# A change to a kernel

A Trainium2 kernel in raw Bass. Each change is traced through the code before it is run; then its result is given, and at the end why.

## The inputs

From the reference program:

~~~python
D_MODEL = 1024
BATCH = 1
SEQ = 128
DEPTH = 2
DEC_BATCH = 1
DEC_SEQ = 256
PAST_LEN = 128
GRID_W = 64
HEAD_DIM = 64
N_Q_HEADS = 8
N_KV_HEADS = 2
GROUP = N_Q_HEADS // N_KV_HEADS
ATT_W = N_Q_HEADS * HEAD_DIM
KV_W = N_KV_HEADS * HEAD_DIM
N_FREQ = HEAD_DIM // 4
ROPE_THETA = 10000.0
CONV_W = 512
POOL_W = 512
POOL_SIZES = (2, 4, 8, 16)
POOL_GROUPS = 4
POOL_GC = POOL_W // POOL_GROUPS
N_BRANCH = 4
BRANCH_W = 512
D_FF = -(-(8 * D_MODEL) // (3 * 256)) * 256
BLOCK = 128
WINDOW = 128
EPS = 1e-6
NEG = -1e30
kernel_name = "hybrid_diffusion_prefix_trunk_step"
_drawn_inputs = setup_inputs
def setup_inputs(seed: int = 0) -> dict:
    key = jax.random.key(seed)
    ks = jax.random.split(key, 32)
    n = lambda k, s, sc: jax.random.normal(k, s, jnp.float32) * sc
    n_in = 2 * ATT_W + 4 * KV_W + 3 * CONV_W + POOL_W + N_BRANCH * D_MODEL
    cshape = (DEC_BATCH, DEPTH, PAST_LEN, N_KV_HEADS, HEAD_DIM)
    return {
        'x_prompt': n(ks[0], (BATCH, SEQ, D_MODEL), 1.0),
        'x_sample': n(ks[1], (DEC_BATCH, DEC_SEQ, D_MODEL), 1.0),
        'cache_k_attn': n(ks[2], cshape, 1.0),
        'cache_v_attn': n(ks[3], cshape, 1.0),
        'cache_k_win': n(ks[4], cshape, 1.0),
        'cache_v_win': n(ks[5], cshape, 1.0),
        'c': n(ks[6], (DEC_BATCH, D_MODEL), 1.0),
        'c_ctx': n(ks[7], (D_MODEL,), 1.0),
        'w_mod': n(ks[8], (DEPTH, D_MODEL, 6 * D_MODEL), 0.5 * D_MODEL ** -0.5),
        'b_mod': n(ks[9], (DEPTH, 6 * D_MODEL), 0.01),
        'g_mix': 1.0 + n(ks[10], (DEPTH, D_MODEL), 0.02),
        'g_ffn': 1.0 + n(ks[11], (DEPTH, D_MODEL), 0.02),
        'w_in': n(ks[12], (DEPTH, D_MODEL, n_in), D_MODEL ** -0.5),
        'gq_attn': 1.0 + n(ks[13], (DEPTH, HEAD_DIM), 0.02),
        'gk_attn': 1.0 + n(ks[14], (DEPTH, HEAD_DIM), 0.02),
        'gq_win': 1.0 + n(ks[15], (DEPTH, HEAD_DIM), 0.02),
        'gk_win': 1.0 + n(ks[16], (DEPTH, HEAD_DIM), 0.02),
        'sink_win': n(ks[17], (DEPTH, N_Q_HEADS), 0.5),
        'conv_w': n(ks[18], (DEPTH, 3, CONV_W), 3 ** -0.5),
        'pool_w': n(ks[19], (DEPTH, POOL_GROUPS, POOL_GC, POOL_GC), POOL_GC ** -0.5),
        'pool_scale': 1.0 + n(ks[20], (DEPTH, POOL_W), 0.1),
        'w_branch': n(ks[21], (DEPTH, N_BRANCH, BRANCH_W, D_MODEL), BRANCH_W ** -0.5),
        'w_out': n(ks[22], (DEPTH, D_MODEL, D_MODEL), D_MODEL ** -0.5),
        'w_gate_up': n(ks[23], (DEPTH, D_MODEL, 2 * D_FF), D_MODEL ** -0.5),
        'w_down': n(ks[24], (DEPTH, D_FF, D_MODEL), D_FF ** -0.5),
    }
def setup_inputs(seed=0):
    import zlib
    import numpy as np
    out = dict(_drawn_inputs(seed))
    spreads = {}
    factors = {'cache_k_attn': 6.536,
     'cache_v_attn': 5.238,
     'cache_k_win': 5.266,
     'cache_v_win': 4.307,
     'b_mod': 3.164,
     'g_mix': 2.835,
     'g_ffn': 7.342,
     'gq_attn': 8.0,
     'gk_attn': 2.848,
     'gq_win': 8.0,
     'gk_win': 2.725,
     'sink_win': 8.0,
     'pool_scale': 2.87}
    for name, (base, spread) in spreads.items():
        noise = np.random.default_rng([zlib.crc32(name.encode()), seed]).standard_normal(out[name].shape)
        drawn = base * np.exp(spread * noise) if base else spread * noise
        out[name] = __import__('jax').numpy.asarray(drawn.astype(out[name].dtype))
    for name, factor in factors.items():
        out[name] = (out[name] * factor).astype(out[name].dtype)
    return out
~~~

## The kernel

This version passes the check below. Parts that the changes do not touch are left out, as marked.

~~~python
from contextlib import ExitStack
import numpy as np
import concourse.bass as bass
import concourse.mybir as mybir
P = 128
F32 = mybir.dt.float32
F32R = mybir.dt.float32r
ALU = mybir.AluOpType
ACT = mybir.ActivationFunctionType
AXX = mybir.AxisListType.X
DEPTH = 2
D = 1024
DC = D // P
T_LAT, T_CTX = 256, 128
T = T_LAT + T_CTX
TT = T // P
PAST = 128
HD = 64
NQ, NKV = 8, 2
QW, KVW = NQ * HD, NKV * HD
GRID_W = 64
N_FREQ = HD // 4
ROPE_THETA = 10000.0
CW = 512
CC = CW // P
POOL_SIZES = (2, 4, 8, 16)
D_FF = -(-(8 * D) // (3 * 256)) * 256
FC = D_FF // P
EPS = 1e-6
NEG = -1e30
SCALE = HD ** -0.5
C_QA, C_KVA = 0, QW
C_QC, C_KVC = QW + 2 * KVW, 2 * QW + 2 * KVW
C_U = 2 * QW + 4 * KVW
C_GB, C_GC, C_PV = C_U + CW, C_U + 2 * CW, C_U + 3 * CW
C_GL = C_U + 4 * CW
LOOKAHEAD = 3
RING = 4
SLAB = 2048
LAT, CTX = slice(0, T_LAT), slice(T_LAT, T)
HALF_SWAP = [i ^ N_FREQ for i in range(32)]
V_BMOD, V_GMIX, V_GFFN, V_CONV, V_PSC, V_GAIN = 0, 48, 56, 64, 76, 80
NV = 84
NVX = NV + 4
M_SH1, M_SC1, M_G1, M_SH2, M_SC2, M_G2 = range(0, 48, 8)
K_ID, K_PERM, K_HEAD, K_MEAN = 0, 128, 256, 258
NK_FIRST = 260
K_MASK, K_COS, K_SIN, K_EDGE = 260, 516, 772, 1028
NK = 1028 + 128
# ... lines 50 to 75 left out
DOTS = 34
AHEAD = ("load", "mod", "sel", "cond_next", "load_next", "dot_next", "load_tail_next")
NA = 20
def attention_step(i):
    m, r = i // 10, i % 10
    if r < 8:
        return m, [r // 2], r % 2
    return m, [2 * (r - 8), 2 * (r - 8) + 1], 2
def plan():
    units, slab_of = [], []
    def add(kind, indices, K, slab):
        slab_of.append(slab)
        for j, i in enumerate(indices):
            units.append(dict(kind=kind[j] if isinstance(kind, tuple) else kind, i=i, K=K,
                              part=j, slab=len(slab_of) - 1, shape=slab[0]))
# ... lines 91 to 96 left out
        for kind, c0 in (("u", C_U), ("gb", C_GB), ("gc", C_GC), ("pv", C_PV)):
# ... lines 98 to 117 left out
    base = {}
    for n, u in enumerate(units):
        base.setdefault(u["kind"], n)
    U = len(units)
    hooks = [[] for _ in range(U)]
# ... lines 123 to 165 left out
    AC = G0 + 32
# ... lines 167 to 173 left out
    F = base["a"]
# ... lines 175 to 177 left out
    for x in range(4):
        hooks[F + 5 + 2 * x].append(("dot_next", x))
        hooks[F + 5 + 2 * x].append(("load_next", x + 2))
    for x in range(16, 20):
        hooks[F + 5 + 2 * x].append(("dot_next", x))
        hooks[F + 5 + 2 * x].append(("load_next", x + 2))
    for x in range(20, DOTS):
        at = base["down"] + 1 + 2 * (x - 20)
        hooks[at].append(("dot_next", x))
        if x + 2 < DOTS:
            hooks[at].append(("load_next", x + 2))
    hooks[base["down"] + 4] += [("load_tail_next", x) for x in range(3)]
    last_unit = {}
    for n, u in enumerate(units):
        last_unit[u["slab"]] = n
    return units, slab_of, hooks, mid, base, last_unit
UNITS, SLABS, HOOKS, MID, BASE, LAST_UNIT = plan()
U, S = len(UNITS), len(SLABS)
N_Q, N_P, N_G = 0, BASE["u"], BASE["gate"]
N_AC, N_O = N_G + 32, BASE["out"]
N_F, N_D = BASE["a"], BASE["down"]
assert U % RING == 0 and S % RING == 0
class Signal:
    def __init__(self, sem, per_layer, before=0, step=1):
        self.sem, self.per_layer, self.before, self.step = sem, per_layer, before, step
    def __call__(self, l, k):
        return self.sem, (l * self.per_layer + (k + self.before + 1)) * self.step
class Steps:
    def __init__(self, sem, sizes, name):
        self.sem, self.sizes, self.name = sem, sizes, name
        self.offset, self.n, self.marks = 0, 0, []
    def made(self, instruction):
        instruction.then_inc(self.sem, 1)
        self.n += 1
        return self.sem, self.offset + self.n
    def enter(self, what, i):
        self.marks.append((what, self.n, self.offset))
        self.offset = self.offset + i * self.sizes.get((self.name, what), 1)
    def leave(self, times):
        what, n, offset = self.marks.pop()
        size = self.n - n
        self.sizes[(self.name, what)] = size
        self.offset, self.n = offset, n + size * times
def program(nc, io, sizes):
    with ExitStack() as ctx:
        base = (nc.sbuf_base + 63) // 64 * 64
        top = base
        def place(name, shape, dt=F32, at=None):
            nonlocal top
            size = (2 if dt == mybir.dt.bfloat16 else 4) * int(np.prod(shape[1:]))
            size = (size + 31) // 32 * 32
            if at is None:
                at, top = top, top + size
            place.end = at + size
            return nc.alloc_sbuf_tensor_at(name, shape, dt, offset=at)
        raw = place("raw", [P, RING, SLAB])
        w_hi = place("w_hi", [P, RING, DC * P], F32R)
        w_lo = place("w_lo", [P, RING, DC * P], F32R)
# ... lines 236 to 240 left out
        G = top
# ... lines 242 to 247 left out
        Z = G + 2 * 16 * T * 4
# ... lines 249 to 258 left out
        ZL = 1 + T_LAT + 1 + T_CTX + 1
        PL = 16 + T_LAT + 16 + T_CTX + 16
# ... lines 261 to 328 left out
        def psum(name, shape):
            return ctx.enter_context(nc.psum_tensor(name, shape, F32))
# ... lines 331 to 333 left out
        def signal(name, per_layer, before=0, step=1):
            return Signal(ctx.enter_context(nc.semaphore(name)), per_layer, before, step)
# ... lines 336 to 364 left out
        hi_ready = signal("hi_ready", U)
# ... lines 366 to 383 left out
        gate_ready = signal("gate_ready", 32)
        merged_hi = signal("merged_hi", 8)
        x_squared = signal("x_squared", 16, before=8)
        ff_tanh = signal("ff_tanh", FC)
        ff_hi = signal("ff_hi", FC)
        cond_tanh = signal("cond_tanh", 0)
        lo_ready = signal("lo_ready", U, before=8)
        vec_ready = signal("vec_ready", 1)
        x_ms_ready = signal("x_ms_ready", 2)
        x_normed = signal("x_normed", 16)
        h_ready = signal("h_ready", 16)
        q_ms_ready = signal("q_ms_ready", 10)
        q_mixed = signal("q_mixed", 10)
        k_ready = signal("k_ready", 2)
# ... lines 398 to 404 left out
        late_ready = signal("late_ready", 4)
# ... lines 406 to 424 left out
        ff_prod = signal("ff_prod", FC)
# ... lines 426 to 429 left out
        dve_step = ctx.enter_context(nc.semaphore("dve_step"))
# ... lines 431 to 436 left out
        pool_step = ctx.enter_context(nc.semaphore("pool_step"))
# ... lines 438 to 447 left out
        def load_vector(engine, k):
# ... lines 449 to 452 left out
            if k < 5:
                r, n, src = rows[k]
                src = src.rearrange("l a (k p) -> (a k) l p", p=P) if k == 3 else src.rearrange("l (k p) -> k l p", p=P)
                engine.dma_start(vec_raw[r:r + n, :, :], src).then_inc(vectors_in.sem, 16)
            elif k < 9:
                g = k - 5
                src = io[("gq_attn", "gk_attn", "gq_win", "gk_win")[g]].unsqueeze(1).unsqueeze(0)
                engine.dma_start(vec_raw[V_GAIN + g:V_GAIN + g + 1, :, :].rearrange("a l (r c) -> a l r c", r=2),
                                 src.broadcast_to([1, DEPTH, 2, HD])).then_inc(vectors_in.sem, 16)
            else:
                src = io["sink_win"].rearrange("l h -> (l h)").unsqueeze(0)
# ... lines 464 to 469 left out
        def start_group(k):
            return k // 2 + 4 * (k % 2)
        def start_slot(k):
            return start_w[:, k % 6, :] if k % 6 < 4 else mod_w[:, k % 6 - 4, :]
        def qk_of(i):
            if i < 2:
                return (k_hi[:, i, PAST:PAST + T], k_lo[i][:, PAST:PAST + T]), q_mix[:, i, :]
            return (q_hi[:, i - 2, :], q_lo[:, i - 2, :]), q_mix[:, 2 + i % 2, :]
        def attended(to, i):
            m, cs, t = attention_step(i)
            return to[:, 8 + 4 * m + cs[0]:9 + 4 * m + cs[-1], P * t:P * t + P]
        def attn_bank(i):
            n = len(attention_step(i)[1])
            return tr[:, 0, 512 - P * n:512].rearrange("p (c q) -> p c q", c=n)
        def sums_of(w):
            return (ps_a, ps_b)[(w.bit_length() - 2) % 2]
        def mod_index(i, it):
            return i + it * 6
        late_bank = [sc[:, 0, :], sc[:, 1, :], tr[:, 1, :], bank[:, (N_F + 3) % RING, :]]
        late_w = [mod_w[:, 0, :], mod_w[:, 1, :], late_w0[:, :], late_w1[:, :]]
        late_row = [mod_row[:, 0, :], mod_row[:, 1, :], next_row[:, 0, :], next_row[:, 1, :]]
        cond_row = nc.dram_tensor("cond_row", (2, D), F32, kind="Internal").ap()
        def run_hooks(engine, l, n, it, hook, takes, mid):
            hooks = mid + HOOKS[n]
            for what, i in hooks:
                if what not in AHEAD:
                    hook(l, what, i, it)
            following = [h for h in hooks if h[0] in takes]
            if following:
                with engine.If(l < DEPTH - 1):
                    for what, i in following:
                        hook(l, what, i, it)
        def load_chunk(engine, to, l, chunk, done):
            engine.dma_start(to, io["w_mod_t"][l, chunk].rearrange("a p k -> p (a k)")).then_inc(done, 16)
        def load_mod(engine, w, l, columns, done):
            src = io["w_mod"][l].rearrange("(k p) c -> p k c", p=P)
            to = w.rearrange("p (k c) -> p k c", k=DC)
            for k in (slice(4, 8), slice(0, 4)):
                engine.dma_start(to[:, k, :], src[:, k, columns]).then_inc(done, 16)
        def weights_of(n, to):
            u = UNITS[n]
            K, j, slot = u["K"], u["part"], u["slab"] % RING
            if u["shape"] == "pair":
                dst = to[:, n % RING, :].rearrange("p (k g c) -> p k g c", k=DC, g=2)
                return dst, raw[:, slot, :].rearrange("p (k g i c) -> p k g i c", k=DC, g=2, i=2)[:, :, :, j, :]
            dst = to[:, n % RING, 0:K * P].rearrange("p (k c) -> p k c", k=K)
            return dst, raw[:, slot, 0:K * 2 * P].rearrange("p (k c) -> p k c", k=K)[:, :, P * j:P * j + P]
        @block.sync
        def _(sp):
            def slab(l, s, it=0, per=0):
                slot = s % RING
                layer = l % DEPTH if s < 2 and not isinstance(l, int) else l
                before, wrap = (s - RING) % S, U if s < RING else 0
                sp.wait_ge(*lo_ready(l, LAST_UNIT[before] - wrap + it * (2 * per)))
                dst, done = raw[:, slot, :], slab_in[slot].sem
                def load(to, rows):
                    sp.dma_start(to, rows).then_inc(done, 16)
                def rows_of(w, c0, stride=0, K=DC, k0=0):
                    c = bass.ds(c0 + it * stride, 256) if per else slice(c0, c0 + 256)
                    to = dst[:, 0:K * 256].rearrange("p (k c) -> p k c", k=K)
                    rows = w.rearrange("(k p) c -> p k c", p=P)
                    load(to[:, 0:K // 2, :], rows[:, k0:k0 + K // 2, c])
                    load(to[:, K // 2:K, :], rows[:, k0 + K // 2:k0 + K, c])
# ... lines 533 to 551 left out
                else:
                    _, s4, k0, K = what
                    rows_of(io["w_down"][l], 256 * s4, K=K, k0=k0)
            sp.dma_start(const[:, 0:NK_FIRST], io["const"][:, 0:NK_FIRST]).then_inc(loaded.sem, 16)
            sp.dma_start(c_raw[0:DC, :], io["c"].rearrange("a (k p) -> (a k) p", p=P)).then_inc(loaded.sem, 16)
            sp.dma_start(c_raw[DC:2 * DC, :], io["c_ctx"].rearrange("(k p) -> k p", p=P)).then_inc(loaded.sem, 16)
            for k in range(10):
                load_vector(sp, k)
            for k in range(8):
# ... lines 561 to 563 left out
                if k >= 6:
                    sp.wait_ge(*start_sum(0, k - 6))
                g = start_group(k)
                load_mod(sp, start_slot(k), 0, slice(256 * g, 256 * g + 256), start_in[k % 6].sem)
            sp.dma_start(const[:, NK_FIRST:], io["const"][:, NK_FIRST:]).then_inc(loaded_all.sem, 16)
            sp.wait_ge(*cond_row_ready(0, 0))
            sp.dma_start(cond_row.rearrange("c (k p) -> (c k) p", p=P), cond_sg[:, 1, :]).then_inc(cond_stored.sem, 16)
            a0, a1 = UNITS[N_AC]["slab"], UNITS[N_O]["slab"]
            f1, d0 = UNITS[N_F + 4]["slab"], UNITS[N_D]["slab"]
            assert (a1 - a0) == 16 and (d0 - f1) == 20
            stores = UNITS[N_P + 8]["slab"]
            with sp.Fori(0, DEPTH) as l:
                for s in range(2, a0):
                    if s == stores:
                        for m, name in enumerate(("attn", "win")):
                            sp.wait_ge(*k_out_ready(l, m))
                            sp.dma_start(io["k_" + name][0, l].rearrange("t h c -> t (h c)"), k_out[:, m, :])\
                                .then_inc(kv_stored.sem, 16)
                            sp.wait_ge(*v_ready(l, m))
                            sp.dma_start(io["v_" + name][0, l].rearrange("t h c -> t (h c)"), vals[:, m, TT, :])\
                                .then_inc(kv_stored.sem, 16)
# ... lines 585 to 598 left out
            for k in range(2 * TT):
                t, half = k // 2, slice(D // 2 * (k % 2), D // 2 * (k % 2) + D // 2)
                sp.wait_ge(*result_out[k % 2](0, t))
                to = io["y_sample"][0, P * t:P * t + P, half] if t < 2 else io["y_prompt"][0, :, half]
                sp.dma_start(to, tok[:, t, half]).then_inc(y_stored.sem, 16)
            sp.wait_ge(*kv_stored(DEPTH - 1, 0))
            sp.wait_ge(*y_stored(0, 2 * TT - 1))
        @block.tensor
        def _(pe):
            def parts(n, k):
                K = UNITS[n]["K"]
                a = slice(k * P, k * P + P)
                return w_hi[:, n % RING, a], w_lo[:, n % RING, a]
            def product(out, w, r, start, stop):
                pe.matmul(out, w[1], r[0], start=start, stop=False)
                pe.matmul(out, w[0], r[1], start=False, stop=False)
                return pe.matmul(out, w[0], r[0], start=False, stop=stop)
            def right_operand(n, k, it):
# ... lines 617 to 624 left out
                if kind == "out":
                    return br_hi[:, k, :], br_lo[:, k, :]
                if kind == "down":
                    return f_hi[:, u["k0"] + k, :], f_lo[:, u["k0"] + k, :]
                return h_hi[:, k, :], h_lo[:, k, :]
            def out_bank(n):
                u = UNITS[n]
                b = (u["i"] % 4) if u["kind"] == "down" else n % RING
                return bank[:, b, 0:T]
            def unit(l, n, it=0, per=0):
                u = UNITS[n]
                pe.wait_ge(*lo_ready(l, n + it * per))
                first, last = u.get("first", True), u.get("last", True)
                for k in range(u["K"]):
                    if k == u["K"] // 2:
                        for what, i in MID[n]:
                            hook(l, what, i, it)
                    ins = product(out_bank(n), parts(n, k), right_operand(n, k, it),
                                  first and k == 0, last and k == u["K"] - 1)
                ins.then_inc(unit_done.sem, 1)
            def three_units(l, n, chunk_ready, chunks=range(DC)):
                if chunks[0] == 0:
                    for m in range(n, n + 3):
                        pe.wait_ge(*lo_ready(l, m))
                for k in chunks:
                    pe.wait_ge(*chunk_ready(k))
                    for m in range(n, n + 3):
                        ins = product(out_bank(m), parts(m, k), right_operand(m, k, 0), k == 0, k == DC - 1)
                        if k == DC - 1:
                            ins.then_inc(unit_done.sem, 1)
            def statistics(l, which):
                pe.wait_ge(*x_summed(l, 7 * which - 1))
                pe.wait_ge(*x_squared(l, 8 * which - 1))
                for t in range(TT):
                    part = slice(P * t, P * t + P)
                    pe.matmul(tr[:, 0, t:t + 1], x_acc[:, part], const[:, K_MEAN:K_MEAN + 1], start=True, stop=False)
                    ins = pe.matmul(tr[:, 0, t:t + 1], x_sq[:, 1, part], const[:, K_MEAN:K_MEAN + 1], start=False, stop=True)
                ins.then_inc(x_stat.sem, 1)
            def broadcast(l, which):
                pe.wait_ge(*x_rs_ready(l, which))
                for t in range(TT):
                    ins = pe.transpose(tr[:, 0, P * t:P * t + P], x_rs[:, t:t + 1].broadcast_to([P, P]), ident)
                ins.then_inc(x_bcast.sem, 1)
            def mod_matmul(out, w, done):
                w = w.rearrange("p (k c) -> p k c", k=DC)
                for k in range(DC):
                    j = k % 4
                    ins = pe.matmul(out[32 * j:32 * j + 32, 0:2 * P], cond[:, k, :], w[:, k, :], start=k < 4, stop=k >= 4)
                ins.then_inc(done, 1)
            def mod_turn(out, row, done):
                for y in range(2):
                    ins = pe.transpose(out[:, P * y:P * y + P], row[:, P * y:P * y + P], ident)
                ins.then_inc(done, 1)
            reader = {}
            def claim(b):
                if reader.get(b):
                    pe.wait_ge(*reader[b])
            def hook(l, what, i, it):
# ... lines 683 to 750 left out
                elif what == "attn":
# ... lines 752 to 758 left out
                    for n in range(len(cs)):
                        to = slice(512 - P * (len(cs) - n), 512 - P * (len(cs) - n) + P)
                        for b, v in enumerate(tiles):
                            for g in range(2):
                                ins = pe.matmul(tr[64 * g:64 * g + 64, 0, to], vals[:, m, v, 64 * g:64 * g + 64],
                                                prob_t[:, i % 2, g, b + n, :], start=b == 0, stop=v == tiles[-1])
                    ins.then_inc(attn_out.sem, 1)
                elif what == "pool":
                    pe.wait_ge(*pool_ready(l, i))
                    pe.wait_ge(*pw_in(l, 0))
                    n = BASE["pv"] + 8 * (i // 2) + i % 2 + 1
                    pe.wait_ge(*lo_ready(l, n + 4))
                    for to, at in ((LAT, 16), (CTX, 32 + T_LAT)):
                        ins = pe.matmul(bank[:, n % RING, to], pw[:, i, :], pin[:, i % 2, at:at + to.stop - to.start],
                                        start=True, stop=True)
                    ins.then_inc(pooled.sem, 1)
            def after(l, n, it=0):
                run_hooks(pe, l, n, it, hook, ("mod", "sel"), [])
            pe.nop().then_inc(unit_done.sem, RING)
            pe.wait_ge(*loaded(0, 2))
            pe.wait_ge(*tok_in(0, TT - 1))
# ... lines 780 to 836 left out
                def late(x):
                    pe.wait_ge(*late_in[x](l, 0))
                    if x == 3:
                        pe.wait_ge(*x_ready(l, 7))
                    mod_matmul(late_bank[x], late_w[x], late_sum.sem)
# ... lines 842 to 864 left out
                    def tail(x):
                        pe.wait_ge(*tail_in[x](0, 0))
                        mod_matmul(tail_bank[x], tail_slab[x], tail_sum.sem)
# ... lines 868 to 885 left out
        def _(act):
            def split(l, n, it=0, per=0):
                u = UNITS[n]
                s = u["slab"]
                act.wait_ge(*slab_in[s % RING](l, s // RING + it * (per // 2 // RING)))
                act.wait_ge(*unit_done(l, n - RING + it * per))
                to, src = weights_of(n, w_hi)
                act.copy(to, src).then_inc(hi_ready.sem, 1)
            def post(l, n, it=0, per=0):
                u = UNITS[n]
                kind, i = u["kind"], u["i"]
                ps = bank[:, n % RING, 0:T]
                if kind in ("out", "proj", "b", "gc"):
                    if kind == "b":
                        k = i + it * 4
                        act.wait_ge(*ff_prod(l, k))
                        c = bass.ds(k, 1) if per else slice(i, i + 1)
                        act.mul(f_hi[:, c, :].rearrange("p a t -> p (a t)"), ff_f[:, i % 2, :], 0.5).then_inc(ff_hi.sem, 1)
                    if kind == "out":
                        square(l, i)
                    return
                if kind == "down":
                    if u["last"]:
                        square(l, 8 + i)
                    return
                act.wait_ge(*unit_done(l, n + it * per))
                if kind == "norm":
                    if i >= 2:
                        act.wait_ge(*q_stat(l, i - 2))
                    act.activation(q_sq[:, i % 2, :], ps, ACT.Square)
                    if i >= 3:
                        act.wait_ge(*q_mixed(l, i - 3))
                    act.copy(q_raw[:, i % 3, :], ps).then_inc(q_copied.sem, 1)
                elif kind == "v":
                    act.copy(v_t[:, i, :], ps).then_inc(v_copied.sem, 1)
                elif kind == "u":
                    act.copy(cu[:, i % 2, :], ps).then_inc(conv_in.sem, 1)
                elif kind == "gb":
                    act.copy(cgb[:, i % 2, :], ps).then_inc(conv_in.sem, 1)
                elif kind == "pv":
                    if i == 0:
                        act.wait_ge(*pads_zeroed(l, 1))
                    if i >= 2:
                        act.wait_ge(*pooled(l, i - 2))
                    act.copy(pin[:, i % 2, 16:16 + T_LAT], ps[:, LAT])
                    act.copy(pin[:, i % 2, 32 + T_LAT:32 + T], ps[:, CTX]).then_inc(pool_in.sem, 1)
                elif kind == "gate":
                    if n == N_G:
                        act.wait_ge(*conv_ready(l, CC - 1))
                    if i >= 12:
                        act.wait_ge(*merge_done(l, i - 12 + it * 8))
                    elif i >= 4:
                        act.wait_ge(*merge_begun(l, i - 4))
                    act.activation(gate_t[:, i % 4, :], ps, ACT.Tanh, scale=0.5).then_inc(gate_ready.sem, 1)
                elif kind == "a":
                    act.activation(ff_t[:, i % 2, :], ps, ACT.Tanh, scale=0.5).then_inc(ff_tanh.sem, 1)
            def merged_chunk(l, d):
                act.wait_ge(*merge_done(l, 16 + d))
                act.mul(br_hi[:, d, :], merged[:, d, :], 0.5).then_inc(merged_hi.sem, 1)
            def square(l, k):
                act.wait_ge(*x_ready(l, k))
                if k % 8 == 1:
                    act.wait_ge(*x_stat(l, k // 8))
                else:
                    act.wait_ge(*x_summed(l, (k - 2) // 8 * 7 + (k - 2) % 8))
                act.activation(x_sq[:, k % 2, :], x[:, k % 8, :], ACT.Square).then_inc(x_squared.sem, 1)
            def hook(l, what, i, it):
# ... lines 953 to 968 left out
                elif what == "cond_next":
                    act.wait_ge(*late_ready(l, 3))
                    act.dma_start(cond_all[:, :, :].rearrange("p c k -> p (c k)"),
                                  cond_row.rearrange("c k -> (c k)").unsqueeze(0).broadcast_to([P, 2 * D])).then_inc(cond_in.sem, 16)
# ... lines 973 to 978 left out
                elif what == "load_tail_next":
                    act.wait_ge(*(ff_split(l, FC - 1) if i == 2 else unit_done(l, N_D - 1)))
                    load_mod(act, tail_slab[i], (l + 1) % DEPTH, slice(256 * (DOTS // 2 + i), 256 * (DOTS // 2 + i + 1)),
                             tail_in[i].sem)
# ... lines 983 to 991 left out
                elif what == "split":
                    act.wait_ge(*(k_ready(l, i) if i < 2 else q_mixed(l, i)))
                    to, src = qk_of(i)
                    act.copy(to[0], src).then_inc(qk_hi.sem, 1)
                elif what == "scores":
                    act.wait_ge(*max_ready(l, i))
# ... lines 998 to 1008 left out
                    if m:
                        act.activation(s_se[:, 0:2 * len(cs)], s_sd[:, 0:2 * len(cs)], ACT.Exp).then_inc(sink_exp.sem, 1)
                elif what == "probsT":
                    act.wait_ge(*probs_turned(l, i))
# ... lines 1013 to 1031 left out
            def norm(l, which, start=None):
                shift = (M_SH1, M_SH2)[which]
                for d in range(DC):
                    if which == 0 and d % 2 == 0:
                        if d and start:
                            start(d // 2)
                        act.wait_ge(*gain_ready(l, d // 2))
                    elif d == 0:
                        act.wait_ge(*gain_ready(l, 4))
                    act.wait_ge(*x_normed(l, 8 * which + d))
                    for c, part in enumerate((LAT, CTX)):
                        ins = act.activation(h_hi[:, d, part], nx[:, d % 4, part], ACT.Identity,
                                             scale=gain[:, which, d, c:c + 1], bias=modc[:, shift + d, c:c + 1])
                    ins.then_inc(h_hi_ready.sem, 1)
            def slot(l, n, it=0, per=0):
                if n + LOOKAHEAD >= U:
                    with act.If(l < DEPTH - 1):
                        split(l + 1, n + LOOKAHEAD - U)
                else:
                    split(l, n + LOOKAHEAD, it, per)
                run_hooks(act, l, n, it, hook, ("load", "mod", "cond_next", "load_next", "load_tail_next"), MID[n])
                post(l, n, it, per)
            for t in range(TT):
                rows = io["x_sample"][0, P * t:P * t + P, :] if t < 2 else io["x_prompt"][0]
                act.dma_start(tok[:, t, :], rows).then_inc(tok_in.sem, 16)
# ... lines 1057 to 1066 left out
            def start(j):
                for k in (2 * j, 2 * j + 1):
                    act.wait_ge(*start_sum(0, k))
                    if k >= 2:
                        act.wait_ge(*start_col(0, k - 2))
                    act.copy(next_row[:, k % 2, :], start_bank[k % 4][:, 0:2 * P]).then_inc(start_row_ready.sem, 1)
            start(0)
            for n in range(LOOKAHEAD):
                split(0, n)
            norm(0, 0, start)
            act.wait_ge(*cond_stored(0, 0))
            with act.Fori(0, DEPTH) as l:
                for n in range(0, N_AC):
                    slot(l, n)
# ... lines 1081 to 1083 left out
                for d in range(4, DC):
                    merged_chunk(l, d)
                for n in range(N_O, N_F):
                    slot(l, n)
                for j in range(4):
                    act.wait_ge(*late_sum(l, j))
                    act.copy(late_row[j], late_bank[j][:, 0:2 * P]).then_inc(late_row_ready.sem, 1)
                norm(l, 1)
                for n in range(N_F, N_F + 4):
                    slot(l, n)
                with act.Fori(0, 4) as it:
                    for n in range(N_F + 4, N_F + 12):
                        slot(l, n, it, 8)
                for n in range(N_F + 36, U):
                    slot(l, n)
                with act.If(l < DEPTH - 1):
                    for j in range(3):
                        act.wait_ge(*tail_sum(0, j))
                        act.copy(tail_row[j], tail_bank[j][:, 0:2 * P]).then_inc(tail_row_ready.sem, 1)
                    norm(l + 1, 0)
            for k in range(1, 2 * TT, 2):
                act.wait_ge(*turned(0, 1 + DC + 2 * DEPTH + k))
                act.copy(tok[:, k // 2, D // 2:], bank[:, k % RING, :]).then_inc(result_out[1].sem, 1)
        @block.vector
        def _(dve):
            chain = Steps(dve_step, sizes, "dve")
            def split(l, n, it=0, per=0):
                dve.wait_ge(*hi_ready(l, n + it * per))
                to, src = weights_of(n, w_lo)
                hi, _ = weights_of(n, w_hi)
                dve.tensor_tensor(to, src, hi.bitcast(F32), ALU.subtract).then_inc(lo_ready.sem, 1)
            def lo_part(to, x_, hi, scale=None):
                if scale is None:
                    return dve.tensor_tensor(to, x_, hi.bitcast(F32), ALU.subtract)
                return dve.scalar_tensor_tensor(to, x_, scale, hi.bitcast(F32), ALU.mult, ALU.subtract)
            def residual(l, n, k):
                u = UNITS[n]
                b = (u["i"] % 4) if u["kind"] == "down" else n % RING
                g = (M_G1 if k < 8 else M_G2) + k % 8
                for c, part in enumerate((LAT, CTX)):
                    xs = x[:, k % 8, part]
                    ins = dve.scalar_tensor_tensor(xs, bank[:, b, part], modc[:, g, c:c + 1], xs, ALU.mult, ALU.add)
                ins.then_inc(x_ready.sem, 1)
            def before_split(l, n, it, per):
                u = UNITS[n]
                kind, i = u["kind"], u["i"]
# ... lines 1130 to 1136 left out
                elif kind == "b":
                    dve.wait_ge(*unit_done(l, n + it * per))
                    dve.wait_ge(*ff_made[i % 2])
                    dve.tensor_tensor(ff_f[:, i % 2, :], ff_s[:, i % 2, :], ps, ALU.mult).then_inc(ff_prod.sem, 1)
                elif kind == "gc":
                    dve.wait_ge(*unit_done(l, n))
# ... lines 1143 to 1147 left out
                elif kind == "proj":
                    b, d = i // 8, i % 8
                    dve.wait_ge(*unit_done(l, n + it * per))
                    dve.wait_ge(*gate_ready(l, i + it * 8))
                    t = gate_t[:, d % 4, :]
                    if b == 0:
                        dve.scalar_tensor_tensor(merged[:, d, :], t, 1.0, ps, ALU.add, ALU.mult).then_inc(merge_begun.sem, 1)
                    else:
                        dve.scalar_tensor_tensor(t, t, 1.0, ps, ALU.add, ALU.mult).then_inc(merge_product.sem, 1)
            def after_split(l, n, it, per):
                u = UNITS[n]
                kind, i = u["kind"], u["i"]
# ... lines 1160 to 1186 left out
            def merged_chunk(l, d):
                dve.wait_ge(*merged_hi(l, d))
                lo_part(br_lo[:, d, :], merged[:, d, :], br_hi[:, d, :], 0.5).then_inc(merged_split.sem, 1)
            def mod_columns(c, src, t, b, summed, done):
                tiles = src[:, 0:2 * P].rearrange("p (y j c) -> p y c j", y=2, j=4)[:, :, 0:2, :]
                dve.reduce_sum(mod_sums[:, t, :, :], tiles, AXX).then_inc(summed[0], 1)
                dve.wait_ge(*summed)
                dve.tensor_tensor(modc[:, c, :], mod_sums[:, t, :, :], b.unsqueeze(2).broadcast_to([P, 2, 2]), ALU.add)\
                    .then_inc(done, 1)
            def hook(l, what, i, it):
# ... lines 1197 to 1255 left out
                elif what == "split":
                    dve.wait_ge(*qk_hi(l, i))
                    to, src = qk_of(i)
                    lo_part(to[1], src, to[0]).then_inc(qk_split.sem, 1)
                elif what == "vt":
                    dve.wait_ge(*v_turned(l, i))
# ... lines 1262 to 1325 left out
            def mean_square(l, which):
                dve.wait_ge(*x_stat(l, which))
                dve.tensor_scalar(x_ms, tr[:, 0, 0:TT], EPS, None, ALU.add).then_inc(x_ms_ready.sem, 1)
            def norm(l, which, start=None):
                sc_, g_ = (M_SC1, M_SC2)[which], (V_GMIX, V_GFFN)[which]
                shift, full = (M_SH1, M_SH2)[which], {}
                def gains(d, n, columns_in, k):
                    dve.wait_ge(*columns_in)
                    dve.scalar_tensor_tensor(gain[:, which, d:d + n, :], modc[:, sc_ + d:sc_ + d + n, :], 1.0,
                                             vec[:, g_ + d:g_ + d + n].unsqueeze(2).broadcast_to([P, n, 2]),
                                             ALU.add, ALU.mult).then_inc(gain_ready.sem, 1)
                    dve.wait_ge(*gain_ready(l, k))
                def normed(d):
                    if d >= 4:
                        dve.wait_ge(*h_hi_ready(l, 8 * which + d - 4))
                    dve.tensor_tensor(nx[:, d % 4, :], x[:, d, :], tr[:, 0, 0:T], ALU.mult).then_inc(x_normed.sem, 1)
                def whole(d):
                    dve.wait_ge(*x_normed(l, 8 * which + d))
                    for c, part in enumerate((LAT, CTX)):
                        ins = dve.tensor_scalar(nf[:, d % 4, part], nx[:, d % 4, part], gain[:, which, d, c:c + 1],
                                                modc[:, shift + d, c:c + 1], ALU.mult, ALU.add)
                    full[d] = chain.made(ins)
                def low(d):
                    dve.wait_ge(*full[d])
                    dve.wait_ge(*h_hi_ready(l, 8 * which + d))
                    lo_part(h_lo[:, d, :], nf[:, d % 4, :], h_hi[:, d, :]).then_inc(h_ready.sem, 1)
                if which:
                    dve.wait_ge(*mod_ready(0, 11))
                    gains(0, DC, tail_ready(l, -1), 4)
                for d in range(DC + 1):
                    if which == 0 and d % 2 == 0 and d < DC:
                        if d:
                            low(d - 1)
                            if start:
                                start(d // 2)
                        gains(d, 2, start_ready(0, d + 1) if start else dot_ready(0, DOTS // 2 - 1), d // 2)
                    if d == 0:
                        dve.wait_ge(*x_bcast(l, which))
                    if d < DC:
                        normed(d)
                    if d and (which or d % 2 or d == DC):
                        low(d - 1)
                    if d < DC:
                        whole(d)
            def slot(l, n, it=0, per=0):
                first = UNITS[n]["kind"] == "down" or (UNITS[n]["kind"] == "out" and n != N_O)
                if first:
                    before_split(l, n, it, per)
                if n + LOOKAHEAD >= U:
                    with dve.If(l < DEPTH - 1):
                        split(l + 1, n + LOOKAHEAD - U)
                else:
                    split(l, n + LOOKAHEAD, it, per)
                run_hooks(dve, l, n, it, hook, ("sel", "dot_next"), MID[n])
                if not first:
                    before_split(l, n, it, per)
                after_split(l, n, it, per)
            made, ff_made = {}, {}
            dve.nop().then_inc(lo_ready.sem, 8)
            dve.nop().then_inc(dot_both.sem, 1)
            dve.nop().then_inc(dot_ready.sem, 1)
            dve.nop().then_inc(tail_ready.sem, 3)
            for k in range(DC):
                dve.wait_ge(*turned(0, k))
# ... lines 1390 to 1407 left out
            def vectors(l, at):
                dve.tensor_copy(vec[:, :], vec_all[:, bass.ds(at, 1), :].rearrange("p a v -> p (a v)"))\
                    .then_inc(vec_ready.sem, 1)
                dve.wait_ge(*vec_ready(l, 0))
                s = chain.made(dve.tensor_scalar(nsink[:, :], sink[:, bass.ds(at, 1), :].rearrange("p a v -> p (a v)"),
                                                 -1.0, None, ALU.mult))
                dve.wait_ge(*s)
            def start(j):
                for k in (2 * j, 2 * j + 1):
                    g = start_group(k)
                    dve.wait_ge(*start_col(0, k))
                    mod_columns(slice(2 * g, 2 * g + 2), start_bank[k % 4], 2 + k % 4, vec_all[:, 0, 2 * g:2 * g + 2],
                                start_added(0, k), start_ready.sem)
# ... lines 1421 to 1466 left out
        def _(pool):
            chain = Steps(pool_step, sizes, "pool")
            def add_square(l, k):
                if k % 8 in (0, 7):
                    return
                pool.wait_ge(*x_squared(l, k))
                if k % 8 == 1:
                    pool.tensor_tensor(x_acc[:, :], x_sq[:, 0, :], x_sq[:, 1, :], ALU.add).then_inc(x_summed.sem, 2)
                    return
                pool.wait_ge(*x_summed(l, k // 8 * 7 + k % 8 - 1))
                pool.tensor_tensor(x_acc[:, :], x_acc[:, :], x_sq[:, k % 2, :], ALU.add).then_inc(x_summed.sem, 1)
# ... lines 1478 to 1497 left out
            def merge(l, i, it):
                d = i % 8
                pool.wait_ge(*merge_product(l, i + it * 8))
                pool.wait_ge(*merge_begun(l, d))
                if i >= 8:
                    pool.wait_ge(*merge_done(l, i - 8 + it * 8))
                m = merged[:, d, :]
                pool.tensor_tensor(m, m, gate_t[:, d % 4, :], ALU.add).then_inc(merge_done.sem, 1)
            def rms(l, which):
                pool.wait_ge(*x_ms_ready(l, which))
                pool.tensor_tensor(x_rs, x_ms, exponent[:, 0:1].broadcast_to([P, TT]), ALU.pow).then_inc(x_rs_ready.sem, 1)
            pool.wait_ge(*chain.made(pool.memset(exponent[:, :], -0.5)))
            for k in range(DC):
                add_square(0, k - 8)
            rms(0, 0)
            pool.wait_ge(*loaded_all(0, 0))
            with pool.Fori(0, DEPTH) as l:
                chain.enter("layer", l)
                pool.wait_ge(*gain_ready(l, 3))
                for m, name in enumerate(("attn", "win")):
                    pool.dma_start(k_past[:, m, :], io["cache_k_" + name][0, l].rearrange("t h c -> t (h c)"))\
                        .then_inc(past_in.sem, 16)
                for m, name in enumerate(("attn", "win")):
                    pool.dma_start(vals[:, m, 0, :], io["cache_v_" + name][0, l].rearrange("t h c -> t (h c)"))\
                        .then_inc(vals_in.sem, 16)
# ... lines 1523 to 1532 left out
                for i in range(8):
                    merge(l, i, 0)
                with pool.Fori(0, 2) as it:
                    for i in range(8, 16):
                        merge(l, i, it)
                for k in range(8):
                    add_square(l, k)
                rms(l, 1)
                for k in range(8, 16):
                    add_square(l, k)
                with pool.If(l < DEPTH - 1):
                    rms(l + 1, 0)
                chain.leave(DEPTH)
SHAPES_OUT = {
    "y_prompt": (1, T_CTX, D), "y_sample": (1, T_LAT, D),
    "k_attn": (1, DEPTH, T_CTX, NKV, HD), "v_attn": (1, DEPTH, T_CTX, NKV, HD),
    "k_win": (1, DEPTH, T_CTX, NKV, HD), "v_win": (1, DEPTH, T_CTX, NKV, HD),
}
def build(make, shapes, sizes):
    nc = make()
    io = {n: nc.dram_tensor(f"in_{n}", s, F32, kind="ExternalInput").ap() for n, s in shapes.items()}
    io |= {n: nc.dram_tensor(f"out_{n}", s, F32, kind="ExternalOutput").ap() for n, s in SHAPES_OUT.items()}
    program(nc, io, sizes)
    return nc
# ... lines 1557 to 1563 left out
    def make():
        return bacc.Bacc("TRN2", target_bir_lowering=False, num_devices=1)
# ... lines 1566 to 1571 left out
~~~

## The check

Each version is built for the chip and then run in the instruction-level simulator with its race detector on. The run must end, and the outputs must be finite and agree with the reference within bounds. A version can fail by a data race, a semaphore race, a deadlock, NaN or inf, wrong values, a read of memory that it has not written, or a refusal by the build. The simulator fills memory that was never written with NaN and refuses most reads of bytes that still belong to an earlier tile.

## Change 1, to the kernel above

~~~diff
--- before.py
+++ after.py
@@ -186,7 +186,8 @@
         hooks[at].append(("dot_next", x))
         if x + 2 < DOTS:
             hooks[at].append(("load_next", x + 2))
-    hooks[base["down"] + 4] += [("load_tail_next", x) for x in range(3)]
+    for x in range(3):
+        hooks[base["down"] + 6 + 6 * x].append(("load_tail_next", x))
     last_unit = {}
     for n, u in enumerate(units):
         last_unit[u["slab"]] = n
@@ -197,6 +198,10 @@
 N_AC, N_O = N_G + 32, BASE["out"]
 N_F, N_D = BASE["a"], BASE["down"]
 assert U % RING == 0 and S % RING == 0
+POOL_UNITS = [3, N_F + 3] + list(range(N_F + 7, N_D, 4)) + list(range(N_D + 3, U, 4))
+POOL_AT = {n: k for k, n in enumerate(POOL_UNITS)}
+POOL_AT[N_F - 1] = 0
+NPL = len(POOL_UNITS)
 class Signal:
     def __init__(self, sem, per_layer, before=0, step=1):
         self.sem, self.per_layer, self.before, self.step = sem, per_layer, before, step
@@ -388,6 +393,7 @@
         ff_hi = signal("ff_hi", FC)
         cond_tanh = signal("cond_tanh", 0)
         lo_ready = signal("lo_ready", U, before=8)
+        pool_lo = signal("pool_lo", NPL, before=2)
         vec_ready = signal("vec_ready", 1)
         x_ms_ready = signal("x_ms_ready", 2)
         x_normed = signal("x_normed", 16)
@@ -521,6 +527,9 @@
                 layer = l % DEPTH if s < 2 and not isinstance(l, int) else l
                 before, wrap = (s - RING) % S, U if s < RING else 0
                 sp.wait_ge(*lo_ready(l, LAST_UNIT[before] - wrap + it * (2 * per)))
+                if LAST_UNIT[before] in POOL_AT and (per == 4 or LAST_UNIT[before] != N_F - 1):
+                    k = POOL_AT[LAST_UNIT[before]]
+                    sp.wait_ge(*pool_lo(l, k - (NPL if wrap else 0) + (it * 2 if per else 0)))
                 dst, done = raw[:, slot, :], slab_in[slot].sem
                 def load(to, rows):
                     sp.dma_start(to, rows).then_inc(done, 16)
@@ -634,6 +643,8 @@
             def unit(l, n, it=0, per=0):
                 u = UNITS[n]
                 pe.wait_ge(*lo_ready(l, n + it * per))
+                if n in POOL_UNITS:
+                    pe.wait_ge(*pool_lo(l, POOL_AT[n] + (it * 2 if per else 0)))
                 first, last = u.get("first", True), u.get("last", True)
                 for k in range(u["K"]):
                     if k == u["K"] // 2:
@@ -1047,7 +1058,7 @@
                 if n + LOOKAHEAD >= U:
                     with act.If(l < DEPTH - 1):
                         split(l + 1, n + LOOKAHEAD - U)
-                else:
+                elif n not in (0, N_F):
                     split(l, n + LOOKAHEAD, it, per)
                 run_hooks(act, l, n, it, hook, ("load", "mod", "cond_next", "load_next", "load_tail_next"), MID[n])
                 post(l, n, it, per)
@@ -1071,7 +1082,7 @@
                         act.wait_ge(*start_col(0, k - 2))
                     act.copy(next_row[:, k % 2, :], start_bank[k % 4][:, 0:2 * P]).then_inc(start_row_ready.sem, 1)
             start(0)
-            for n in range(LOOKAHEAD):
+            for n in range(LOOKAHEAD + 1):
                 split(0, n)
             norm(0, 0, start)
             act.wait_ge(*cond_stored(0, 0))
@@ -1088,6 +1099,7 @@
                 for j in range(4):
                     act.wait_ge(*late_sum(l, j))
                     act.copy(late_row[j], late_bank[j][:, 0:2 * P]).then_inc(late_row_ready.sem, 1)
+                split(l, N_F + 3)
                 norm(l, 1)
                 for n in range(N_F, N_F + 4):
                     slot(l, n)
@@ -1100,6 +1112,7 @@
                     for j in range(3):
                         act.wait_ge(*tail_sum(0, j))
                         act.copy(tail_row[j], tail_bank[j][:, 0:2 * P]).then_inc(tail_row_ready.sem, 1)
+                    split(l + 1, 3)
                     norm(l + 1, 0)
             for k in range(1, 2 * TT, 2):
                 act.wait_ge(*turned(0, 1 + DC + 2 * DEPTH + k))
@@ -1108,6 +1121,9 @@
         def _(dve):
             chain = Steps(dve_step, sizes, "dve")
             def split(l, n, it=0, per=0):
+                if n in POOL_UNITS:
+                    dve.nop().then_inc(lo_ready.sem, 1)
+                    return
                 dve.wait_ge(*hi_ready(l, n + it * per))
                 to, src = weights_of(n, w_lo)
                 hi, _ = weights_of(n, w_hi)
@@ -1506,10 +1522,17 @@
             def rms(l, which):
                 pool.wait_ge(*x_ms_ready(l, which))
                 pool.tensor_tensor(x_rs, x_ms, exponent[:, 0:1].broadcast_to([P, TT]), ALU.pow).then_inc(x_rs_ready.sem, 1)
+            def low(l, n, it=0):
+                pool.wait_ge(*hi_ready(l, n + it * 8))
+                to, src = weights_of(n, w_lo)
+                hi, _ = weights_of(n, w_hi)
+                pool.tensor_tensor(to, src, hi.bitcast(F32), ALU.subtract).then_inc(pool_lo.sem, 1)
+            pool.nop().then_inc(pool_lo.sem, 2)
             pool.wait_ge(*chain.made(pool.memset(exponent[:, :], -0.5)))
             for k in range(DC):
                 add_square(0, k - 8)
             rms(0, 0)
+            low(0, 3)
             pool.wait_ge(*loaded_all(0, 0))
             with pool.Fori(0, DEPTH) as l:
                 chain.enter("layer", l)
@@ -1538,10 +1561,20 @@
                 for k in range(8):
                     add_square(l, k)
                 rms(l, 1)
-                for k in range(8, 16):
+                low(l, N_F + 3)
+                with pool.Fori(0, 4) as it:
+                    for n in (N_F + 7, N_F + 11):
+                        low(l, n, it)
+                for n in (N_F + 39, N_F + 43):
+                    low(l, n)
+                for k in range(8, 16, 2):
+                    low(l, N_D + 4 * (k - 8) + 3)
+                    low(l, N_D + 4 * (k - 8) + 7)
                     add_square(l, k)
+                    add_square(l, k + 1)
                 with pool.If(l < DEPTH - 1):
                     rms(l + 1, 0)
+                    low(l + 1, 3)
                 chain.leave(DEPTH)
 SHAPES_OUT = {
     "y_prompt": (1, T_CTX, D), "y_sample": (1, T_LAT, D),
~~~

### Trace

1. The diff, in order.
   - (a) The hook `load_tail_next` moves from one unit, down+4, to down+6, +12 and +18.
   - (b) New tables `POOL_UNITS`, `POOL_AT`, `NPL`.
   - (c) New semaphore `pool_lo`, 20 per layer, before=2.
   - (d) `slab` on sync gains a `pool_lo` wait before it refills `raw`.
   - (e) `unit` on PE gains a `pool_lo` wait.
   - (f) ACT skips the splits of units 3 and N_F+3 in their slots and does them earlier: 3 at the start and before `norm(l + 1, 0)`, N_F+3 before `norm(l, 1)`.
   - (g) DVE `split` of a pool unit becomes `dve.nop().then_inc(lo_ready.sem, 1)`.
   - (h) Pool gains `low`, which writes `w_lo` from `raw` and `w_hi`, and its calls.

2. Numbers. FC = 22, so a and b make 44 units. The gate and proj span is 64 units and out has 8. `low` reaches N_D+31, and the hooks reach down+27, so down has 32 units. With 28 units before the gates, N_G=28, N_AC=60, N_O=92, N_F=100, N_D=144, U=176, S=88. The first 28 rest partly on the left-out plan; only residues mod 4 matter, and U % RING == 0 agrees. `POOL_UNITS` = 3, 103, 107..143 (10), 147..175 (8), so NPL=20. All are 3 mod 4, ring slot 3.

3. Does Pool's order match `POOL_AT`? The nop gives 2 and `low(0, 3)` gives 3; `pool_lo(0,0)` = 0+0+2+1 = 3. Then 103 gives 4 (k=1). The loop gives 107, 111 at it=0 (k=2,3) and 131, 135 at it=3 (k=8,9). Then 139, 143 (k=10,11), and 147, 151 through 171, 175 (k=12..19). `low(l+1, 3)` gives 23 = `pool_lo(1,0)`. Every count agrees.

4. Sync. For s=53 in the f loop, `LAST_UNIT[49]` = 99, with `POOL_AT[99]=0` plus it*2. At it=0 it waits for k=0, long met. At it=1 the unit is 107, k=2; at it=4 it is 131, k=8. For s=55, 103+8·it has k=1+2·it, and it=4 gives 135, k=9. The loop header is left out, but the `per == 4` test and the 20-slab assert fit four slabs over five trips. At the wrap, s=1 follows 171: k=18-20=-2, target 1 in layer 0, met by the nop, and 21 in layer 1, which is exactly unit 171. s=3 gives 2 and 22. So `raw` is not refilled under Pool's read.

5. PE. `three_units` takes units 0..2, 92..94 and 100..102, none a pool unit. `unit` waits on `POOL_AT[n] + it*2` when `per` is set, the right k for 107 and 111. The calls themselves are left out.

6. ACT order. `hi_ready` is a count, so splits must stay in order. The start now does 0,1,2,3 and slot 1 does 4. Slot 99 does 102, then `split(l, N_F + 3)`, then slot 101 does 104. Unit 3 of the next layer follows slot 175's split of unit 2. `unit_done(0,-1)` is 4, given by PE's nop of RING. Unit 3 shares slab 1 with unit 2, which was already needed there. Nothing in the moved split waits on the norm it precedes.

7. Is `w_lo` slot 3 free when Pool writes? `low` waits on `hi_ready(n)`, and ACT issued that after `unit_done(n-4)`, so PE has finished reading. Bank 3 in the f part: ACT's post of the b unit n-4 waits on `ff_prod`, the DVE read of that bank, and ACT's split of n comes in the next slot. The chain `ff_prod`, `hi_ready`, `pool_lo`, PE closes that reuse without the nop. For 103, `late_bank[3]` is read by the copies before the split, and DVE's own read of it in `mod_columns` comes before its nop for 103, which PE's `lo_ready` wait needs first.

8. Could Pool's new order deadlock? Pool does `low` 147, 151, then `add_square` 8 (returns) and 9. `x_squared(l,9)` comes from ACT's post of the last unit of output i=1. If the four K parts of a column pair run consecutively, that is unit 151, already served. Next come 155, 159, then squares 10 and 11 at 158 and 159; then 163, 167; then 171, 175. No cycle. If four outputs were interleaved, the last part of i=1 would be 157, and Pool would wait with 155 unserved. The order is in the left-out plan. The tuple `_, s4, k0, K` and the eight-unit spacing fit the first order, so no finding is made here.

9. The tail loads are only later, and their release waits are unchanged. down+18 = 162 is inside U, ACT issues them before `tail_sum` is needed, and the PE tail waits on `tail_in`. Pool's operands are all SBUF. The `w_lo` pattern has at most three free dims, as on DVE. The Trainium skill gives GpSimd no PSUM access, and none is used.

10. Now (g). `lo_ready` is one count, raised by `tensor_tensor` for most units and by a bare nop for pool units. Can the nop's increment come before the preceding split's? The Trainium skill's PSUM page says that a nop is a sequencer instruction, that the sequencer waits only for prior instructions to be dispatched, and that a semaphore increment on a trailing nop is not a completion signal. So it may fire while a DVE op is in flight.

11. First trips. For 3 and 103 a norm lies between split(n-1) and the nop, and its waits, such as `x_normed`, depend on later DVE results, so split 2 or 102 has finished. For 107, split(106) is in slot 103. There `ff_prod` follows it and the nop comes in slot 104. Whether a wait such as `ff_hi` closes that gap is in the left-out `after_split`.

12. The down part. `slot` runs `before_split` first for down. In slot 147 DVE issues split(150), a 5- or 6-chunk subtract. Its hook `dot_next` is inside `dve.If(l < DEPTH - 1)` and is not taken in layer 1. Slot 148 is not the last part of an output in the order of step 8, so no residual is expected there (`before_split` is partly left out). Then comes the nop for 151. No printed wait lies between the subtract and the nop.

13. Values in layer 1. `lo_ready(1,150)` = 176+150+8+1 = 335. Before split(150) completes the count is 334. An early nop makes it 335, and PE's `pe.wait_ge(*lo_ready(l, n + it * per))` for 150 passes while slot 2 of `w_lo` is still being written. Unit 150 has no `pool_lo` wait, since 150 is not in `POOL_UNITS`. The wait can thus be met by two different increments. The same pair returns at (154,155), (158,159) and so on. Sync's waits on pool units are safe: 336 needs both increments.

14. Could timing hide it? PE reaches 150 three units after slot 147, so values may still come out right; a detector of semaphore order does not depend on that. If the build or simulator runs a nop in order with engine completion, the hole closes. The printed code does not settle that.

15. Weighing. The counts, `raw` reuse, `w_lo` reuse and Pool's order close on the printed lines, with the down order as a residual deadlock risk. The one fault met on the stated rules is the bare nop on `lo_ready` behind an in-flight subtract. The forecast is a semaphore race at PE's `lo_ready` wait for a unit just before a pool unit, with a pass as the close alternative.

Verdict before the run: it fails with a semaphore race (chance of passing: 47 in 100).

### Result

The version failed with a semaphore race.

~~~text
SemaphoreRace: DVE (I-11128) increments semaphore 169:lo_ready from 335 to 336 and is not ordered after SP (I-12273)'s wait for it >= 334, which can be met by DVE (I-11087) (incremented it to 333), DVE (I-11101) (incremented it to 334) and also by DVE (I-11087) (incremented it to 333) and this update: on hardware the wait may pass after either.
~~~

## Trying a fix

Steps 10 to 13 found it: the bare nop. 335 to 336 is unit 151's nop in layer 1 (176+151+9); the wait for 334 is SP's on unit 149, not PE's 335. The nop must follow the preceding split's completion; one wait in DVE `split` covers every pool unit.

~~~diff
--- before.py
+++ after.py
@@ -1123,4 +1123,5 @@
             def split(l, n, it=0, per=0):
                 if n in POOL_UNITS:
+                    dve.wait_ge(*lo_ready(l, n - 1 + it * per))
                     dve.nop().then_inc(lo_ready.sem, 1)
                     return
~~~

The nop now follows a wait for 335, so its increment is ordered after those of units 149 and 150 and cannot stand in for either. Totals stay the same. All pool units are 3 modulo 4, so `n - 1` is an earlier DVE split of the same layer and trip, and the wait cannot form a cycle. What remains is a bank or Pool ordering fault late in layer 1 that the first message hid, so a pass is likely. Chance of passing: 86 in 100.

The patched version passed the check.

The patched version passes, which bears out that the nop was the fault; it was not run on a chip. The wait cures it and keeps Pool's share of the work, but DVE's sequencer now waits for the preceding subtract before each nop. Counting only real splits in `lo_ready`, with every wait on it renumbered and a further PE wait before unit 103 for DVE's `mod_columns` read of `late_bank[3]`, would remove the nop instead. The forecast's "the same layer and trip" is false: slot 103 issues split 106, before the loop, and slot 175 the next layer's split 2. DVE's own loop is left out; ACT's printed loop has this shape. Both splits still come earlier in DVE's order, so the wait forms no cycle.

## Why change 1 failed

The Trainium skill's PSUM page decides it: a nop is a sequencer instruction, issued once earlier ones are dispatched, so its increment is no completion signal. A chip could therefore refill the `raw` slot of units 148 and 149 while DVE still reads it; no run shows wrong bytes. Before the change each split's own `tensor_tensor`, in a strict FIFO, raised the count.

The trace in hindsight. The forecast was right. Step 10 decided it, with step 12's missing wait in layer 1. Step 15 named another instance, PE's wait for a unit just before a pool unit. Step 13 looked at sync only for "waits on pool units" and so missed sync's wait on 149; its PE case follows the same rule, but the message does not report it. The result settles step 14: the checker does not order a nop behind DVE work. Steps 11 and 12 leaned on the partly left-out `after_split` and `before_split`. Step 8's deadlock doubt rested on the left-out plan; the patched version keeps that Pool order and ran to its end.

To carry over. When work moves to another engine and a nop is left behind to keep a shared count in step, check every wait on that count, the buffer-refill waits included, for whether the nop can stand in for an earlier engine instruction still in flight.
